# A change to a kernel

A Trainium2 kernel in Tile. Each change is traced through the code before it is run; then its result is given, and at the end why.

## The inputs

From the reference program:

~~~python
D_MODEL = 1024
BATCH = 1
SEQ = 512
DEPTH = 1
HEAD_DIM = 64
ATTN_SCALE = HEAD_DIM ** -0.5
SWA_Q_HEADS = 8
SWA_KV_HEADS = 2
SWA_GROUP = SWA_Q_HEADS // SWA_KV_HEADS
SWA_WINDOW = 128
SWA_BLOCK = 128
MOBA_HEADS = 8
MOBA_BLOCK = 256
MOBA_TOPK = 3
MOBA_Q_CHUNK = 32
NUM_BUCKETS = 32
MAX_EXACT = NUM_BUCKETS // 2
MAX_DISTANCE = 2048
N_ATTN_HEADS = SWA_Q_HEADS + MOBA_HEADS
SWA_Q_W = SWA_Q_HEADS * HEAD_DIM
SWA_KV_W = SWA_KV_HEADS * HEAD_DIM
MOBA_W = MOBA_HEADS * HEAD_DIM
N_BRANCHES = 2
IN_WIDTHS = (SWA_Q_W, SWA_KV_W, SWA_KV_W, MOBA_W, MOBA_W, MOBA_W, D_MODEL, D_MODEL)
IN_TOTAL = SWA_Q_W + 2 * SWA_KV_W + 3 * MOBA_W + N_BRANCHES * D_MODEL
D_FF = 4 * D_MODEL
N_MOD = 6
RMS_EPS = 1e-6
DEPTH_2 = 2
N_EVEN = (DEPTH_2 + 1) // 2
N_ODD = DEPTH_2 // 2
MIX_W = D_MODEL
A_WIDTH = MIX_W // 2
A_GROUPS = 8
A_GDIM = A_WIDTH // A_GROUPS
CHUNK = 128
B_WIDTH = MIX_W // 2
B_HEADS = 8
B_HDIM = B_WIDTH // B_HEADS
QBLOCK = 128
C_HEADS = 4
C_V = MIX_W // C_HEADS
def setup_inputs(seed=0):
    out = dict(first_inputs(seed))
    for name, value in second_inputs(seed + 1).items():
        if name != "x":
            out[name + "_2"] = value
    return out
def setup_inputs(seed=0):
    import zlib
    import numpy as np
    out = dict(_drawn_inputs(seed))
    spreads = {}
    factors = {'norm1_g': 7.591,
     'norm2_g': 2.879,
     'attn_sinks': 64.0,
     'sg_ln_g_2': 4.029,
     'sg_ln_b_2': 8.0,
     'sb_q_norm_g_2': 6.675,
     'sb_k_norm_g_2': 6.704,
     'od_conv_b_2': 8.0,
     'od_i_b_2': 64.0,
     'od_out_norm_g_2': 3.662}
    for name, (base, spread) in spreads.items():
        noise = np.random.default_rng([zlib.crc32(name.encode()), seed]).standard_normal(out[name].shape)
        drawn = base * np.exp(spread * noise) if base else spread * noise
        out[name] = jnp.asarray(drawn.astype(out[name].dtype))
    for name, factor in factors.items():
        out[name] = (out[name] * factor).astype(out[name].dtype)
    return out
~~~

## The kernel

This version passes the check below. Parts that the changes do not touch are left out, as marked.

~~~python
import math
from contextlib import ExitStack
import numpy as np
import concourse.bacc as bacc
import concourse.bass as bass
import concourse.tile as tile
from concourse import mybir
from concourse.bass_utils import run_bass_kernel_spmd
F32 = mybir.dt.float32
F32R = mybir.dt.float32r
I32 = mybir.dt.int32
AF = mybir.ActivationFunctionType
OP = mybir.AluOpType
PSUM = bass.MemoryType.PSUM
DRAM = bass.MemoryType.DRAM
NT = 512
P = 128
HALVES = slice(0, NT // 2), slice(NT // 2, NT)
D = 1024
KT = 8
# ... lines 21 to 28 left out
OFF = 16
# ... lines 30 to 44 left out
class Weave:
    def __init__(self, B):
        self.B, self.t, self.tasks, self.on = B, 0.0, [], False
        self.banks = [0.0] * 3
    def placed(self, ins, out, x):
# ... lines 50 to 53 left out
        for _, c in x.ap[1:]:
# ... lines 55 to 59 left out
    def spawn(self, gen):
        self.tasks.append([gen, 0.0])
    def ready(self):
        for task in self.tasks:
            nb = self.due(task)
            if nb is not None and nb <= self.t:
                return task
        return None
    def due(self, task):
        nb = task[1]() if callable(task[1]) else task[1]
        return None if nb is None else max(nb, self.banks[0])
    def run(self, fill):
        self.on = True
        fill = iter(fill)
        more = True
        while more or self.tasks:
            task = self.ready()
            if task is not None:
# ... lines 78 to 81 left out
            elif more:
# ... lines 83 to 89 left out
        self.on = False
    def skip(self):
        times = [self.due(task) for task in self.tasks]
        self.t = max(self.t, min(v for v in times if v is not None))
class Build:
    def __init__(self, nc, tc, ctx, a, out, dbg=None):
        self.nc, self.tc, self.a, self.out, self.dbg = nc, tc, a, out, dbg
        self.ctx = ctx
        self.weave = Weave(self)
        self.lean = False
        pool = lambda **k: ctx.enter_context(tc.tile_pool(**k))
        self.cn = pool(name="cn", bufs=1)
        self.xp = pool(name="xp", bufs=1)
        self.ap = pool(name="ap", bufs=1)
        self.wp = pool(name="wp", bufs=1)
        self.sm = pool(name="sm", bufs=1)
        self.ps = pool(name="ps", bufs=1, space=PSUM)
        self.dr = pool(name="dr", bufs=1, space=DRAM)
        self.gap(self.sm, 16)
    def gap(self, pool, n):
        self.nc.vector.memset(pool.tile([P, n], F32, name="gap"), 0.0)
    def dump(self, name, ap):
        if self.dbg is not None and name in self.dbg:
            self.nc.sync.dma_start(self.dbg[name], ap)
    def vec(self, name, j=0, n=1):
        o, w = VEC[name]
        return self.vecs[:, o + j:o + j + n]
# ... lines 117 to 140 left out
    def acc(self):
        return self.ps.tile([P, NT], F32, name="acc", bufs=3)
    def pm2(self):
        return self.ps.tile([P, NT], F32, name="pm", bufs=3)
    def pg(self):
        return self.ps.tile([P, NT], F32, name="pg", bufs=1)
    def pmisc(self):
        self.weave.banks = self.weave.banks[1:] + [self.weave.t + BANK]
# ... lines 149 to 166 stand in the diff
        self.weave.placed(self.nc.tensor.matmul(out, w, x, start=start, stop=stop), out, x)
    def tr(self, out, x):
        self.weave.placed(self.nc.tensor.transpose(out, x, self.ident[:x.shape[0], :x.shape[0]]), out, x)
    def mm3(self, acc, wh, wl, xh, xl, start, stop):
        mm = self.mm
        mm(acc, wh, xh, start=start, stop=False)
        mm(acc, wh, xl, start=False, stop=False)
        mm(acc, wl, xh, start=False, stop=stop)
    def gemm_t(self, *args, **kw):
        for _ in self.gemm_t_steps(*args, **kw):
            pass
# ... lines 178 to 189 stand in the diff
            apart = last is not None and ms == [len(srcs) - 1]
            for c in HALVES if apart or (halves and m == 0) else (slice(0, NT),):
                if apart and c.start:
                    accs = [self.acc()]
                if c.start and not apart:
                    lag = (0, 3, 6)
                steps = sorted((i + lag[b], b, i) for i in range(kt) for b in range(len(ms)))
                if late is not None and m == 0:
                    steps = sorted((i >= late, b, i) for i in range(kt) for b in range(len(ms)))
                for _, b, i in steps:
                    k = ks[i]
                    while xs[k] is None:
                        yield "wait"
                    s = slice(k * P, k * P + P)
                    h, l = ws[b]
                    self.mm3(accs[b][:, c], h[:, s], l[:, s], xs[k][0][:, c], xs[k][1][:, c], i == 0, i == kt - 1)
                    yield
                if apart:
                    last(c, accs[0])
            for i, acc in zip(ms, accs):
                if not apart:
                    evac(i, acc)
            m += len(ms)
    def gemm_n_steps(self, srcs, xs, evac):
        accs = [self.acc() for _ in range(3)] + [self.pg()]
        mm = self.mm
        for b in range(4):
            h, l = self.load_w(srcs[b], pool_l=self.lean)
            for i in range(4):
                t = slice(i * P, i * P + P)
                for kk in range(2):
                    k = 2 * b + kk
                    s = slice(kk * NT, kk * NT + NT)
                    xh, xl = xs[k]
                    mm(accs[i], xh[:, t], h[:, s], start=(k == 0), stop=False)
                    mm(accs[i], xl[:, t], h[:, s], start=False, stop=False)
                    mm(accs[i], xh[:, t], l[:, s], start=False, stop=(k == KT - 1))
                    yield
        for i in range(4):
            evac(i, accs[i])
    def act_hl(self, k):
        return (self.ap.tile([P, NT], F32R, name=f"aH{k}"), self.ap.tile([P, NT], F32R, name=f"aL{k}"))
    def split(self, hl, src):
        nc = self.nc
        nc.scalar.activation(hl[0], src, AF.Copy)
        nc.vector.tensor_tensor(hl[1], src, hl[0], op=OP.subtract)
    def rsqrt(self, out, a, eps):
# ... lines 237 to 244 left out
        for _ in range(3):
# ... lines 246 to 248 left out
    def sumsq(self, src, k, tag="ssq", scale=1.0, apart=False):
        nc = self.nc
        if k == 0:
            s = self.sm.tile([P, NT], F32, name=tag, bufs=1)
            nc.scalar.activation(s, src, AF.Square, scale=scale)
            self.cur[tag] = s
        else:
            q = self.sm.tile([P, NT], F32, name="sq", bufs=2)
            nc.scalar.activation(q, src, AF.Square, scale=scale)
            if apart:
                return q
            nc.vector.tensor_tensor(self.cur[tag], self.cur[tag], q, op=OP.add)
    def mean_rows(self, *parts, pool=None):
        ps = (pool or self.pg)()
        for i, q in enumerate(parts):
            self.mm(ps, self.colD.to_broadcast([P, P]), q, start=(i == 0), stop=(i == len(parts) - 1))
        return ps
    def rstd_rows(self, ms, name="R"):
        nc = self.nc
        R = self.sm.tile([P, NT], F32, name=name, bufs=1)
        nc.scalar.activation(R, ms, AF.Ln, bias=self.eps)
        nc.scalar.activation(R, R, AF.Exp, scale=-0.5)
        return R
    def cols_of(self, R, pool=None):
        nc = self.nc
        pc = (pool or self.pg)()
        for i in range(4):
            self.mm(pc[:, i:i + 1], R[0:1, i * P:i * P + P], self.ones[0:1, 0:1], start=True, stop=True)
# ... lines 277 to 279 left out
    def modulate(self, x, k, R, A, shift, hl=None, c=slice(0, NT)):
        nc = self.nc
        h, l = hl or self.act_hl(k)
        t = self.tmp()[:, c]
        nc.vector.scalar_tensor_tensor(t, x[:, c], A[:, k:k + 1], R[:, c], op0=OP.mult, op1=OP.mult)
        b = shift[:, k:k + 1]
        nc.scalar.activation(h[:, c], t, AF.Identity, bias=b)
        nc.vector.scalar_tensor_tensor(l[:, c], t, b, h[:, c].bitcast(F32), op0=OP.add, op1=OP.subtract)
        return h, l
    def split_gain(self, x, k, g):
        nc = self.nc
        h, l = self.act_hl(k)
        nc.scalar.activation(h, x, AF.Copy, scale=g)
        nc.vector.scalar_tensor_tensor(l, x, g, h.bitcast(F32), op0=OP.mult, op1=OP.subtract)
# ... lines 294 to 296 left out
        B = Build(nc, tc, ctx, a, out, dbg)
        B.cur = {}
# ... lines 299 to 301 left out
def block_one(B):
    nc, tc, a = B.nc, B.tc, B.a
    with ExitStack() as st:
        at = st.enter_context(tc.tile_pool(name="at", bufs=1))
        nc.scalar.preload_act_table_set("natural_log_exp_and_others")
        B.tmp = lambda: at.tile([P, NT], F32, name="s2", bufs=16)
        X = []
        for k in range(KT):
            t = B.xp.tile([P, NT], F32, name="X", bufs=8)
# ... lines 311 to 353 left out
                r = B.wp.tile([P, 1024], F32, name="wraw", bufs=4)
# ... lines 355 to 373 left out
        ms = B.pmisc()
        for k in range(KT):
            q = at.tile([P, NT], F32, name="s2", bufs=16)
# ... lines 377 to 382 left out
        R = B.rstd_rows(ms)
# ... lines 384 to 386 left out
        s2 = lambda dt=F32R: at.tile([P, NT], dt, name="s2", bufs=16)
        xt = lambda: B.xp.tile([P, NT], F32R, name="X", bufs=8)
# ... lines 389 to 412 left out
        H = []
        ws = [B.load_w(w_in[m], pool_h=True) for m in range(3)]
# ... lines 415 to 417 left out
        accs = [B.acc() for _ in range(3)] + [B.pg(), B.pout(), B.pmisc()]
# ... lines 419 to 447 left out
        def qk(j):
            hl = []
            def evac(i, acc):
# ... lines 451 to 456 left out
        ms = [None] * 8
# ... lines 458 to 465 left out
        def ev_ya(j, acc):
            ms[j] = B.xp.tile([P, NT], F32, name="X", bufs=8)
# ... lines 468 to 471 left out
        def ev_yb(j, acc):
# ... lines 473 to 475 left out
            hl = (s2(), s2())
            B.split(hl, ms[j])
            MG[j] = hl
        X = []
        def load_x(m):
            t = B.xp.tile([P, NT], F32, name="X", bufs=8)
# ... lines 482 to 484 left out
        def ev_o(m, acc):
# ... lines 486 to 488 left out
            if m == 6:
                end["q"] = B.sm.tile([P, NT], F32, name="sq", bufs=2)
                B.tmp = lambda: at.tile([P, NT], F32, name="gt", bufs=4)
                for c in HALVES:
                    W.spawn(norm2(c))
        end = {"H": [None] * KT, "R": B.sm.tile([P, NT], F32, name="R", bufs=1)}
# ... lines 495 to 509 left out
        def half(c, ks=range(KT)):
            for k in ks:
                end["H"][k] = B.modulate(X[k], k, end["R"], A2, mod[:, 24:32], end["H"][k], c)
        def norm2_end(c, ps):
            R = end["R"][:, c]
# ... lines 515 to 518 left out
        def steps():
# ... lines 520 to 535 left out
            yield from B.gemm_t_steps([a["w_out"][m] for m in range(8)], MG, ev_o, group=3, pool_l=(6, 7),
                                      last=ev_last)
# ... lines 538 to 543 left out
        B.lean = False
# ... lines 545 to 547 left out
        B.X = X
    with ExitStack() as st:
        hp = st.enter_context(tc.tile_pool(name="hp", bufs=1))
        at = hp
        B.tmp = lambda: hp.tile([P, NT], F32, name="hd", bufs=22)
        H = end["H"]
# ... lines 554 to 566 left out
    return bass.AP(tensor=t.tensor, offset=t.offset + P - 1, ap=[t.ap[0], [P, 4], [-1, P]])
# ... lines 568 to 576 left out
    B.strip = B.dr.tile([16, 640], F32, name="strip")
# ... lines 578 to 583 left out
def bias_tile(B, at, h, off, n):
    t = B.strip
    bt = at.tile([P, NT], F32, name="bt", bufs=4)[:, :n]
    src = bass.AP(tensor=t.tensor, offset=t.offset + h * 640 + off, ap=[[1, P], [1, n]])
    B.nc.scalar.dma_start(bt, src)
    return bt
class Attention:
    def __init__(self, B, at):
        self.B, self.at, self.W = B, at, B.weave
        self.free = {"S": 3, "PT": 3}
        self.when, self.pts = {}, {}
        self.start = self.po = 0.0
# ... lines 596 to 604 left out
    def head(self, key, h, b, q, k, strip, spans, qk_banks, pt_banks, times, sink=None):
        B, at, W, free = self.B, self.at, self.W, self.free
# ... lines 607 to 618 left out
        for bank in qk_banks:
# ... lines 620 to 627 left out
            for i in bank:
                n = spans[i][1] - spans[i][0]
                S[i] = big[:, o:o + n]
                nc.vector.tensor_tensor_reduce(out=S[i], in0=scores[i], in1=bias[:, nb - n:], scale=1.0,
                                               scalar=-3e38 if sink is None else sink, op0=OP.add, op1=OP.max,
                                               accum_out=mx[:, i:i + 1])
                o += n
            if bank is not qk_banks[-1]:
                yield W.t
        nc.vector.tensor_scalar(nm, mx, -1.0, None, op0=OP.mult)
        for bank in qk_banks:
            for i in bank:
                nc.scalar.activation(S[i], S[i], AF.Exp, bias=nm[:, i:i + 1], accum_out=sm[:, i:i + 1])
        if sink is not None:
# ... lines 642 to 651 left out
        for bi, bank in enumerate(pt_banks):
            ps, w = B.pmisc(), 0
            for kt in bank:
                qs = [i for i in range(4) if spans[i][0] <= kt * P < spans[i][1]]
                for i in qs:
                    c = kt * P - spans[i][0]
# ... lines 658 to 660 left out
                res[kt] = (pt[:, o + w - n:o + w], qs[0] * P)
            if bi % 2 == 0:
                nc.scalar.activation(pt[:, o:o + w], ps[:, :w], AF.Copy)
# ... lines 664 to 666 left out
            if bank is not pt_banks[-1]:
# ... lines 668 to 670 left out
    def ready(self, kind, j, *needs):
        def f():
# ... lines 673 to 675 left out
            return max([self.po] + [t for _, t in heads] + [self.when[n] for n in needs])
        return f
    def done(self, po, res, j):
        B, at = self.B, self.at
        hl = (at.tile([P, NT], F32R, name="oh", bufs=8), at.tile([P, NT], F32R, name="oh", bufs=8))
        B.split(hl, flip_blocks(po))
        self.free["PT"] += 2
        self.po = self.W.t + 2.0
        yield self.W.t + 1.8
        res[j] = hl
    def swa_pair(self, j, va, res):
        B = self.B
        yield self.ready("a", j, "va")
        po = B.pout()
        for i in range(4):
            for kt in range(max(0, i - 1), i + 1):
                for b in range(2):
                    pt, q0 = self.pts["a", j, b][0][kt]
                    B.mm(po[64 * b:64 * b + 64, i * P:i * P + P], va[:, kt, 64 * b:64 * b + 64],
                         pt[:, i * P - q0:i * P + P - q0], start=(kt == max(0, i - 1)), stop=(kt == i))
        yield from self.done(po, res, j)
    def moba_pair(self, j, vb, res):
        B = self.B
        yield self.ready("b", j, "vb", "wa")
        po = B.pout()
        for kt in range(4):
            for b in range(2):
                h = 2 * j + b
                pt, q0 = self.pts["b", j, b][0][kt]
                B.mm(po[64 * b:64 * b + 64, q0:NT], vb[kt][:, 64 * h:64 * h + 64], pt, start=(kt == 0), stop=(kt == 3))
        yield from self.done(po, res, j)
def mlp(B, hp, w1, w2, H, upd, group=1, pool_l=(), during=None, mid=None, last=None):
    nc = B.nc
    for c in range(4):
        hs = []
        def ev(m, acc):
            r = hp.tile([P, NT], F32, name="rl", bufs=3)
            nc.scalar.activation(r, acc, AF.Relu)
            nc.vector.tensor_tensor(r, r, acc, op=OP.mult)
            hl = (hp.tile([P, NT], F32R, name="hd", bufs=22), hp.tile([P, NT], F32R, name="hd", bufs=22))
            B.split(hl, r)
            hs.append(hl)
        first = dict(group=group, pool_l=pool_l, halves=during is not None) if c == 0 else {}
        for i, _ in enumerate(B.gemm_t_steps([w1[c * 8 + m] for m in range(8)], H, ev, **first)):
            B.weave.on = bool(first) and during is not None and i < 24
            if B.weave.on:
                during(i)
        if mid is not None and c == 0:
            mid()
        B.gemm_t([w2[c * 8 + m] for m in range(8)], hs, lambda m, acc: upd(m, acc, c == 3),
                 last=last if c == 3 else None)
def block_two(B):
    nc, tc, a, X = B.nc, B.tc, B.a, B.X
    with ExitStack() as st:
        ev = st.enter_context(tc.tile_pool(name="ev", bufs=1))
        gg = B.cn.tile([P, 8], F32, name="gg")
# ... lines 732 to 776 stand in the diff
        l = lp.tile([P, w], F32R, name=ln, bufs=bufs)[:, o:o + n]
        self.B.split((h, l), src)
        return h, l
    def weights(self, w, p):
        B, hp, nc = self.B, self.hp, self.B.nc
        r = []
        for b in range(2):
            t = B.wp.tile([P, 1024], F32, name="wraw", bufs=4)
# ... lines 785 to 791 stand in the diff
        add(nc.vector, r[1][:, a], r[1][:, a], r[1][:, b])
        add(nc.vector, eb[:, b], eb[:, a], r[1][:, b])
        v = (hp, "vH", hp, "vL", 3, 1024, 0)
        aw = self.hl(r[1], v)
        add(nc.vector, r[0][:, b], r[0][:, b], eb[:, b])
        eb = self.hl(eb, v)
        c = self.hl(r[0][:, b], (hp, "uH", hp, "uL", 2, 512, 0))
        cut = lambda hl, c: tuple(t[:, c] for t in hl)
        return {1: cut(u, a), 2: cut(u, b), 5: cut(aw, a), 4: cut(aw, b), 7: cut(eb, a), 6: cut(eb, b), 3: c}
    def mm(self, ps, u, q, i):
        s = slice(i * P, i * P + P)
        h, l = u[q]
# ... lines 804 to 869 stand in the diff
            nc.scalar.activation(R2, R2, AF.Exp, scale=-1.0)
        def upd(m, acc, last):
            t = B.sm.tile([P, NT], F32, name="sq", bufs=2)
            nc.vector.tensor_tensor(t, acc, R2, op=OP.mult)
            nc.vector.tensor_tensor(X[m], X[m], t, op=OP.add)
            if last and layer == 0:
                B.sumsq(X[m], m)
                B.dump(f"x4_{m}", X[m])
            if last and layer == 1:
                nc.sync.dma_start(B.out[:, m, :], X[m])
        def end(c, acc):
            t = B.sm.tile([P, NT], F32, name="sq", bufs=2)[:, c]
            nc.vector.tensor_tensor(t, acc[:, c], R2[:, c], op=OP.mult)
            nc.vector.tensor_tensor(X[7][:, c], X[7][:, c], t, op=OP.add)
            nc.sync.dma_start(B.out[:, 7, c], X[7][:, c])
# ... lines 885 to 896 stand in the diff
    nc, a, X = B.nc, B.a, B.X
    w = a["ev_in"]
    s2 = lambda: ev.tile([P, NT], F32, name="s2", bufs=16)
    gqk = B.cn.tile([P, 1], F32, name="gqk")
    nc.vector.tensor_tensor(gqk, B.vec("qg"), B.vec("kg"), op=OP.mult)
    nc.vector.tensor_scalar(gqk, gqk, 0.125, None, op0=OP.mult)
    qs, ks = [None] * 4, [None] * 4
    W = B.weave
    when, row = {}, {}
    def stats():
        l1 = B.sm.tile([P, NT], F32, name="sq", bufs=2)
        m2 = B.sm.tile([P, NT], F32, name="sq", bufs=2)
        R = B.sm.tile([P, NT], F32, name="R", bufs=1)
        er = ev.tile([P, NT], F32, name="er")
        yield W.t + 3.0
        ms = B.mean_rows(B.cur["ssq"], pool=B.pmisc)
        mf = B.mean_rows(B.cur["ssf"], pool=B.pmisc)
        nc.scalar.activation(l1, ms, AF.Ln, bias=B.eps)
        nc.scalar.activation(m2, l1, AF.Exp, scale=-1.0)
# ... lines 916 to 920 left out
        nc.scalar.activation(R, R, AF.Exp, scale=-0.5)
        nc.scalar.activation(l1, l1, AF.Exp, scale=-0.5)
# ... lines 923 to 925 left out
        for k in range(KT):
            nc.vector.scalar_tensor_tensor(X[k], X[k], B.vec("fg", k), l1, op0=OP.mult, op1=OP.mult)
            B.dump(f"xf_{k}", X[k])
    def ev_qk(m, acc):
        t = s2()
        nc.scalar.activation(t, acc, AF.Copy)
        sq = ev.tile([P, NT], F32, name="ge", bufs=3)
        nc.scalar.activation(sq, acc, AF.Square)
        W.spawn(norm_qk(m, t, sq))
    def norm_qk(m, t, sq):
# ... lines 936 to 938 left out
        ps = B.pmisc()
        B.mm(ps, B.cst("hsel"), sq)
# ... lines 941 to 943 left out
        nc.scalar.activation(g, g, AF.Exp, scale=-0.5)
# ... lines 945 to 947 left out
        else:
            nc.vector.tensor_tensor(t, t, g, op=OP.mult)
            ks[j] = t
        when["qk", m] = W.t + 3.5
    vs = []
    def ev_v(i, acc):
        t = s2()
        nc.scalar.activation(t, acc, AF.Copy, scale=row["rc"][:, i:i + 1])
        vs.append(t)
        when["v", i] = W.t + 1.0
    def gelu(t):
        g = ev.tile([P, NT], F32, name="ge", bufs=3)
        c = math.sqrt(2.0 / math.pi)
        nc.scalar.activation(g, t, AF.Square)
# ... lines 962 to 966 left out
        nc.scalar.activation(g, g, AF.Exp, scale=-1.0)
# ... lines 968 to 970 left out
    for t, n in ((lng, "ln_g"), (lnb, "ln_b")):
        s = a[n]
        nc.scalar.dma_start(t, bass.AP(tensor=s.tensor, offset=s.offset, ap=[[0, P], [1, NT]]))
# ... lines 974 to 979 left out
    def ev_vg(i, acc):
        t = s2()
        nc.scalar.activation(t, acc, AF.Copy, scale=row["rc"][:, i:i + 1])
# ... lines 983 to 989 left out
        nc.scalar.activation(rs, rs, AF.Exp, scale=-0.5)
        nc.vector.tensor_scalar(t, t, mv[:, 0:1], rs, op0=OP.subtract, op1=OP.mult)
        nc.gpsimd.tensor_tensor(t, t, lng, op=OP.mult)
        nc.gpsimd.tensor_tensor(t, t, lnb, op=OP.add)
        vg.append(t)
        when["vg"] = W.t + 12.0
    ys, Y = [None] * 8, [None] * 8
    def ev_u(m, acc):
        t = s2()
# ... lines 999 to 1001 left out
    def gate(j, u):
        yield W.t + 7.0
        yield lambda: when.get("vg")
        ps = B.pmisc()
        for n in range(4):
            for b in range(2):
                g = 2 * j + b
                B.mm(ps[64 * b:64 * b + 64, n * P:n * P + P], vg[n][:, 64 * g:64 * g + 64], sgw[:, g, :])
# ... lines 1010 to 1013 left out
        B.dump(f"ya_{j}", u)
        ys[j] = u
        split_y()
    free = {"hl": 2, "z": 3, "start": 0.0}
    def stick_pair(j):
# ... lines 1019 to 1022 left out
        po = B.pout()
        for i in range(4):
            for b in range(2):
                h = 2 * j + b
                A, o = As[b][0], STICK[i]
                B.mm(po[64 * b:64 * b + 64, i * P:NT], vs[i][:, 64 * h:64 * h + 64], A[:, o:o + NT - i * P],
                     start=(i == 0), stop=(i == 3))
        t = ev.tile([P, NT], F32, name="oT", bufs=4)
        nc.scalar.activation(t, po, AF.Copy)
        ys[4 + j] = t
        B.dump(f"yb_{j}", t)
        split_y()
        free["z"] += 2
    def stick_head(j, b, As):
        need = ("qk", 2 * j), ("qk", 2 * j + 1)
        def may():
            if free["hl"] and free["z"] and all(n in when for n in need):
# ... lines 1040 to 1042 left out
        free["hl"] -= 1
        free["z"] -= 1
        r = slice(64 * b, 64 * b + 64)
# ... lines 1046 to 1049 left out
        at = []
        for c in range(3):
            stick_scores(B, ev, qs[j][r], ks[j][r], z, h, l, parts[c])
            at.append(W.t + LAT)
# ... lines 1054 to 1058 left out
        stick_weights(B, z, h, l, parts[2])
        free["hl"] += 1
        As[b] = z, W.t + 2.3
    def split_y():
        for k in range(KT):
            if when.get("H") and ys[k] is not None and Y[k] is None:
                Y[k] = B.act_hl(k)
# ... lines 1066 to 1071 stand in the diff
    def steps():
        yield from B.gemm_t_steps([w[8], w[12], w[9], w[13]], H, ev_qk, group=3)
        for op in ("v", 2, "g", 3):
            if op == "v":
                yield from B.gemm_n_steps([a["ev_v"][b] for b in range(4)], H, ev_v)
            elif op == "g":
                yield from B.gemm_n_steps([a["ev_vg"][b] for b in range(4)], H, ev_vg)
            else:
                j = int(op)
                yield from B.gemm_t_steps([w[8 + j], w[12 + j]], H, lambda m, acc: ev_qk(2 * j + m, acc))
        yield from B.gemm_t_steps([w[m] for m in range(4)], H, ev_u)
        when["H"] = True
        split_y()
        yield from B.gemm_t_steps([a["ev_out"][m] for m in range(8)], Y, ev_o, group=3, ks=(0, 1, 4, 5, 2, 6, 3, 7))
# ... lines 1086 to 1088 left out
    B.lean = True
    W.run(steps())
    B.lean = False
STICK = (0, 512, 1024, 896)
def stick_scores(B, ev, q, k, z, h, l, tiles):
# ... lines 1094 to 1096 left out
    c = slice(o0, o0 + w)
    ps = B.pmisc()
    for i in tiles:
        o = STICK[i] - o0
        B.mm(ps[:, o:o + NT - i * P], k[:, i * P:i * P + P], q[:, i * P:NT])
# ... lines 1102 to 1105 left out
    nc.scalar.activation(z[:, o0 + dg:o0 + w], ps[:, dg:w], AF.Copy)
# ... lines 1107 to 1111 left out
    nc.scalar.activation(h[:, c], e[:, :w], AF.Copy)
    nc.vector.tensor_tensor(l[:, c], e[:, :w], h[:, c], op=OP.subtract)
def stick_weights(B, z, h, l, tiles):
# ... lines 1115 to 1117 left out
    c = slice(o0, o0 + w)
    ps = B.pmisc()
    for i in tiles:
        b, n = STICK[i] - o0, NT - i * P
        for jt in range(i, 4):
            d, oj = (jt - i) * P, STICK[jt]
            wt = B.ntri if jt == i else B.nones
            for s in (h, l):
# ... lines 1126 to 1132 stand in the diff
    def norm():
        yield W.t + 5.0
        nc.scalar.activation(R, B.mean_rows(B.cur["ssq"], pool=B.pmisc), AF.Ln, bias=B.eps)
        nc.scalar.activation(R, R, AF.Exp, scale=-0.5)
        yield W.t + 2.5
        pc = B.pmisc()
        for i in range(4):
            B.mm(pc[:, i:i + 1], R[0:1, i * P:i * P + P], B.ones[0:1, 0:1])
        nc.vector.tensor_copy(rc, pc[:, 0:4])
    w = a["od_in"]
    s2 = lambda: od.tile([P, NT], F32, name="s2", bufs=8)
    rows = od.tile([36, NT], F32, name="grow")
    Fc = od.tile([4, NT], F32, name="Fc")
    rm = od.tile([36, NT], F32, name="rm")
    Mr = od.tile([4, NT], F32, name="Mr")
    cols = od.tile([P, 4, 36], F32, name="gcol")
    mrows = B.dr.tile([4, NT], F32, name="mrows")
    def ev_g(acc):
        nc.vector.tensor_tensor(rows, acc[0:36], R[0:36], op=OP.mult)
        nc.vector.tensor_scalar(rows, rows, B.vec("gateb")[0:36], None, op0=OP.add)
        f = rows[32:36]
        e = od.tile([P, NT], F32, name="th", bufs=2)
# ... lines 1155 to 1157 left out
        nc.vector.scalar_tensor_tensor(Fc, f, 0.0, e[32:36], op0=OP.min, op1=OP.subtract)
        nc.vector.tensor_tensor_scan(Fc, B.ones[0:4, 0:1].to_broadcast([4, NT]), Fc, 0.0, op0=OP.mult, op1=OP.add)
        nc.vector.memset(rm, 0.0)
        nc.vector.tensor_tensor(rm[0:4], rows[0:4], Fc, op=OP.subtract)
        nc.vector.tensor_tensor_scan(Mr, rm[0:4], rm[0:4], 0.0, op0=OP.max, op1=OP.max)
        nc.vector.tensor_tensor(Fc, Fc, Mr, op=OP.add)
        nc.scalar.activation(rm[32:36], Fc, AF.Exp, scale=-1.0)
        yield W.t + 8.0
        ps = B.pmisc()
# ... lines 1167 to 1170 left out
        B.dump("odM", Mr)
    ong = od.tile([P, 8], F32, name="ong5")
    nc.vector.tensor_scalar(ong, B.vec("ong", 0, 8), 0.5, None, op0=OP.mult)
    qc, kc, vv = [None] * 4, [None] * 4, [[None] * 4, [None] * 4]
    def ev_c(m, acc):
        j, isk = m // 2, m % 2
        ch = j + 4 * isk
        p = od.tile([P, NT + 64], F32, name="cp", bufs=2)
        nc.gpsimd.memset(p[:, 0:3], 0.0)
        nc.vector.tensor_tensor(p[:, 3:NT + 3], acc, R, op=OP.mult)
        y = s2()
        nc.scalar.activation(y, p[:, 3:NT + 3], AF.Identity, bias=B.vec("convb", ch), scale=B.vec("convw", 3 * 8 + ch))
        for tap in (2, 1, 0):
            nc.vector.scalar_tensor_tensor(y, p[:, tap:tap + NT], B.vec("convw", tap * 8 + ch), y, op0=OP.mult, op1=OP.add)
        th = od.tile([P, NT], F32, name="th", bufs=2)
        nc.scalar.activation(th, y, AF.Tanh, scale=0.5)
        nc.vector.scalar_tensor_tensor(y, th, 1.0, y, op0=OP.add, op1=OP.mult)
        (kc if isk else qc)[j] = y
    order = []
    for j in range(4):
        order += [w[j], w[4 + j]]
    gw = od.tile([P, KT, 32], F32, name="gw")
    B.gap(od, 40)
    nc.scalar.dma_start(gw.rearrange("p a b -> p (a b)"), a["od_gate"])
    nc.vector.tensor_tensor(gw, gw, B.vec("mixg", 8, 8)[:, :, None].to_broadcast([P, KT, 32]), op=OP.mult)
    def gates():
        yield W.t + 6.0
        pa = B.pmisc()
        for k in range(KT):
            g = slice(32 * (k % 4), 32 * (k % 4) + 32)
            B.mm(pa[g], gw[:, k], B.X[k], start=k < 4, stop=k >= 4)
        part = od.tile([P, NT], F32, name="th", bufs=2)
        nc.scalar.activation(part, pa, AF.Copy)
        yield W.t + 1.5
        pa = B.pmisc()
        B.mm(pa[0:36], B.cst("gsel"), part)
        yield from ev_g(pa)
    def ev_v(c, i, acc):
        t = od.tile([P, 576], F32, name="v", bufs=8)[:, :514].rearrange("p (a b) -> p a b", a=2)
        nc.gpsimd.memset(t[:, :, 256:257], 1.0)
        nc.scalar.activation(t[:, :, 0:256], acc.rearrange("p (a b) -> p a b", a=2), AF.Copy, scale=rc[:, i:i + 1])
        vv[c][i] = t
    def steps():
        yield from B.gemm_t_steps(order, H, ev_c, group=3, pool_l=(0, 1, 3, 4, 5))
        for c in range(2):
            yield from B.gemm_n_steps([a["od_v"][c * 4 + b] for b in range(4)], H, lambda i, acc: ev_v(c, i, acc))
    W.spawn(norm())
    W.spawn(gates())
    W.run(steps())
    cs = 0.25 * 128 ** -0.5
    off = (0, 512, 1024, 896)
    ys = []
    for h in range(4):
        wt = od.tile([P, 1280], F32, name="W", bufs=2)
        mb = od.tile([P, NT], F32, name="mb", bufs=2)
        nc.scalar.dma_start(mb, bass.AP(tensor=mrows.tensor, offset=mrows.offset + h * NT, ap=[[0, P], [1, NT]]))
        for i in range(4):
            n, o = NT - i * P, off[i]
            e = od.tile([P, NT], F32, name="tw", bufs=3)
            nc.vector.tensor_scalar(e[:, :n], mb[:, i * P:], cols[:, i, h:h + 1], 0.0, op0=OP.subtract, op1=OP.max)
            nc.scalar.activation(e[:, :n], e[:, :n], AF.Exp, scale=-1.0)
            nc.gpsimd.tensor_tensor(e[:, :P], e[:, :P], B.cst("causal"), op=OP.mult)
            ps = B.pmisc()
            B.mm(ps[:, :n], kc[h][:, i * P:i * P + P], qc[h][:, i * P:], start=True, stop=True)
            nc.vector.scalar_tensor_tensor(wt[:, o:o + n], ps[:, :n], cs, e[:, :n], op0=OP.mult, op1=OP.mult)
        num = od.tile([P, 4, 257], F32, name="num", bufs=2)
        msq = B.sm.tile([P, 4], F32, name="msq", bufs=2)
        for t in range(4):
            ps = B.pmisc()
            for i in range(t + 1):
                o = off[i] + (t - i) * P
                B.mm(ps[:, :257], wt[:, o:o + P], vv[h // 2][i][:, h % 2, :], start=(i == 0), stop=(i == t))
            nc.scalar.activation(num[:, t, :], ps[:, :257], AF.Copy)
            sq = od.tile([P, 256], F32, name="sq", bufs=1)
            nc.scalar.activation(sq, ps[:, :256], AF.Square, accum_out=msq[:, t:t + 1])
# ... lines 1246 to 1251 left out
        nc.vector.scalar_tensor_tensor(q, msq, 1.0 / 256, q, op0=OP.mult, op1=OP.add)
        y = B.sm.tile([P, 4], F32, name="oy", bufs=2)
        B.rsqrt(y, q, 1e-37)
        for t in range(4):
            nc.scalar.activation(num[:, t, :256], num[:, t, :256], AF.Copy, scale=y[:, t:t + 1])
        for f in range(2):
# ... lines 1258 to 1265 stand in the diff
        g = od.tile([P, NT], F32, name="th", bufs=2)
        nc.vector.tensor_tensor(g, acc, R, op=OP.mult)
# ... lines 1268 to 1277 stand in the diff
def blk_t(w):
    k, n = w.shape
    kt = min(k // P, KT)
    c = k // (kt * P)
    return np.ascontiguousarray(
        w.reshape(c, kt, P, n // P, P).transpose(0, 3, 2, 1, 4).reshape(c * (n // P), P, kt * P))
# ... lines 1284 to 1316 left out
def layout(ins):
# ... lines 1318 to 1323 left out
    two = lambda v: np.concatenate([v, v]).reshape(P, 1)
    d["vecs"] = np.ascontiguousarray(np.concatenate([
        cols(f["c"], 8), cols(f["ada_b"], 48), cols(f["norm1_g"], 8), cols(f["norm2_g"], 8), cols(f["final_g"], 8),
        cols(f["mix_norm_g_2"], 16), cols(f["mlp_norm_g_2"], 16), two(f["sb_q_norm_g_2"][0]), two(f["sb_k_norm_g_2"][0]),
        cols(f["od_conv_w_2"][0], 32), cols(f["od_conv_b_2"], 8), cols(f["od_out_norm_g_2"], 8),
        np.broadcast_to(f["attn_sinks"], (P, 8)), gateb], axis=1))
    d["x"] = np.ascontiguousarray(f["x"][0].T.reshape(KT, P, NT).transpose(1, 0, 2))
    w = f["ada_w"][0]
    d["ada"] = np.ascontiguousarray(w[:, :2048].reshape(KT, P, 2, 8, P).transpose(3, 1, 0, 2, 4).reshape(8, P, 2048))
# ... lines 1333 to 1340 left out
    d["w1"] = blk_t(f["w_mlp_in"][0])
# ... lines 1342 to 1359 left out
    d["od_gate"] = np.ascontiguousarray(g.reshape(KT, P, 32).transpose(1, 0, 2).reshape(P, 256))
    d["od_out"] = blk_t(f["od_w_out_2"][0])
    return d
def kernel(**inputs):
# ... lines 1364 to 1366 left out
    out = nc.dram_tensor("out", (P, KT, NT), F32, kind="ExternalOutput").ap()
# ... lines 1368 to 1373 left out
~~~

## The check

Each version is built for the chip and then run in the instruction-level simulator with its race detector on. The run must end, and the outputs must be finite and agree with the reference within bounds. A version can fail by a data race, a semaphore race, a deadlock, NaN or inf, wrong values, a read of memory that it has not written, or a refusal by the build. The simulator fills memory that was never written with NaN and refuses most reads of bytes that still belong to an earlier tile. Tile gives a tile its slot at its first write; tiles of one tag take their slots in the order in which the code first writes them, while other ready work may be reordered; a deadlock over slots is found when the kernel is built.

## Change 1, to the kernel above

~~~diff
--- before.py
+++ after.py
@@ -149,18 +149,18 @@
         return self.ps.tile([P, NT], F32, name="pm", bufs=3)
     def pout(self):
         return self.ps.tile([P, NT], F32, name="po", bufs=1)
-    def load_w(self, src, n=1024, pools=None, pool_h=False, pool_l=False):
+    def load_w(self, src, n=1024, pools=None, pool_h=False, pool_l=False, off=0):
         nc = self.nc
         (hp, hn, hb), (lp, ln, lb) = pools or ((self.wp, "wH", 3), (self.wp, "wL", 3))
         r = self.wp.tile([P, 1024], F32, name="wraw", bufs=4)
         nc.sync.dma_start(r[:, :n], src)
         w = 1024 if pools else 1024 + 64
-        h = hp.tile([P, w], F32R, name=hn, bufs=hb)
+        h = hp.tile([P, w], F32R, name=hn, bufs=hb)[:, off:]
         if pool_h:
             nc.gpsimd.tensor_scalar(h[:, :n], r[:, :n], 1.0, 0.0, op0=OP.mult, op1=OP.add)
         else:
             nc.scalar.activation(h[:, :n], r[:, :n], AF.Copy)
-        l = lp.tile([P, w], F32R, name=ln, bufs=lb)
+        l = lp.tile([P, w], F32R, name=ln, bufs=lb)[:, off:]
         (nc.gpsimd if pool_l else nc.vector).tensor_tensor(l[:, :n], r[:, :n], h[:, :n], op=OP.subtract)
         return h, l
     def mm(self, out, w, x, start=True, stop=True):
@@ -178,12 +178,12 @@
     def gemm_n(self, *args):
         for _ in self.gemm_n_steps(*args):
             pass
-    def gemm_t_steps(self, srcs, xs, evac, group=1, kt=KT, pool_l=(), ks=None, halves=False, last=None, late=None):
+    def gemm_t_steps(self, srcs, xs, evac, group=1, kt=KT, pool_l=(), ks=None, halves=False, last=None, late=None, shift=()):
         m = 0
         while m < len(srcs):
             g = group if m == 0 else 1
             ms = list(range(m, min(m + g, len(srcs))))
-            ws = [self.load_w(srcs[i], kt * P, pool_l=i in pool_l or self.lean) for i in ms]
+            ws = [self.load_w(srcs[i], kt * P, pool_l=i in pool_l or self.lean, off=OFF if i in shift else 0) for i in ms]
             accs = [self.acc() for _ in ms]
             lag = (0, 0, 3)
             ks = ks or range(kt)
@@ -732,45 +732,58 @@
         nc.vector.tensor_tensor(gg, B.vec("fg", 0, 8), B.vec("mixg", 0, 8), op=OP.mult)
         H = [B.split_gain(X[k], k, gg[:, k:k + 1]) for k in range(KT)]
         even_mixer(B, ev, H)
-    sq_mlp(B, 0)
+    with ExitStack() as st:
+        sq_mlp(B, 0, st.enter_context(tc.tile_pool(name="yp0", bufs=1)))
+    st1 = ExitStack()
+    yp = st1.enter_context(tc.tile_pool(name="yp1", bufs=1))
     with ExitStack() as st:
         od = st.enter_context(tc.tile_pool(name="od", bufs=1))
         H = [B.split_gain(X[k], k, B.vec("mixg", 8 + k)) for k in range(KT)]
-        Y = odd_mixer(B, od, H)
-        def od_o(m, acc):
-            nc.vector.tensor_tensor(X[m], X[m], acc, op=OP.add)
-            B.sumsq(X[m], m)
-            B.dump(f"x5_{m}", X[m])
-        B.gemm_t([a["od_out"][m] for m in range(8)], Y, od_o, group=3)
-    sq_mlp(B, 1)
+        Y = odd_mixer(B, od, yp, H)
+    def od_o(m, acc):
+        nc.vector.tensor_tensor(X[m], X[m], acc, op=OP.add)
+        B.sumsq(X[m], m)
+        B.dump(f"x5_{m}", X[m])
+    B.gemm_t([a["od_out"][m] for m in range(8)], Y, od_o, group=3)
+    with st1:
+        sq_mlp(B, 1, yp)
 class Pairs:
-    def __init__(self, B, hp, X, gain):
-        self.B, self.hp = B, hp
+    def __init__(self, B, hp, yp, X, w, gain):
+        self.B, self.hp, self.yp = B, hp, yp
         nc = B.nc
+        self.u0 = [B.load_w(w[b], off=OFF) for b in range(2)]
+        g = [hp.tile([P, 4, NT], F32R, name=n) for n in ("gH", "gL")]
+        self.t, self.x1, self.x2 = [], [], []
+        for i in range(4):
+            t = hp.tile([P, 1024], F32, name="rl", bufs=4)
+            for b, hl in enumerate(((g[0][:, i], g[1][:, i]), B.act_hl(2 * i))):
+                u = t[:, b * NT:b * NT + NT]
+                nc.scalar.activation(u, X[2 * i + b], AF.Copy, scale=gain(2 * i + b))
+                B.split(hl, u)
+                (self.x1, self.x2)[b].append(hl)
+            self.t.append(t)
+    def sums(self):
+        B, hp, nc = self.B, self.hp, self.B.nc
         lo, hi = HALVES
         self.x = []
-        g = [hp.tile([P, 4, NT // 2], F32R, name=n) for n in ("gH", "gL")]
-        tmp = lambda: hp.tile([P, 1024], F32, name="rl", bufs=4)
+        cut = lambda hl, c: tuple(t[:, c] for t in hl)
         for i in range(4):
-            t1, t2, e, f = [t[:, c] for t in (tmp(), tmp()) for c in (slice(0, NT), slice(NT, 2 * NT))]
-            for t, k in ((t1, 2 * i), (t2, 2 * i + 1)):
-                nc.scalar.activation(t, X[k], AF.Copy, scale=gain(k))
-            x11 = g[0][:, i], g[1][:, i]
-            B.split(x11, t1[:, lo])
+            t1, t2 = self.t[i][:, :NT], self.t[i][:, NT:]
+            ef = self.hidden()
+            e, f = ef[:, :NT], ef[:, NT:]
             nc.vector.tensor_tensor(e[:, lo], t1[:, lo], t1[:, hi], op=OP.subtract)
             swap = lambda t: bass.AP(tensor=t.tensor, offset=t.offset + NT // 2, ap=[t.ap[0], [-(NT // 2), 2], [1, NT // 2]])
             nc.vector.tensor_tensor(f.rearrange("p (a b) -> p a b", a=2), swap(t2), swap(t1), op=OP.subtract)
-            b = B.act_hl(2 * i)
-            B.split(b, t2)
             nc.vector.scalar_tensor_tensor(e[:, hi], e[:, lo], -1.0, t2[:, hi], op0=OP.mult, op1=OP.subtract)
             nc.vector.tensor_tensor(f[:, hi], f[:, lo], f[:, hi], op=OP.subtract)
             eh = B.act_hl(2 * i + 1)
             B.split(eh, e)
             fh = tuple(hp.tile([P, NT], F32R, name=f"f{n}{i}") for n in "HL")
             B.split(fh, f)
-            cut = lambda hl, c: tuple(t[:, c] for t in hl)
-            self.x.append({1: x11, 2: cut(b, lo), 3: cut(b, hi), 5: cut(eh, lo), 6: cut(eh, hi),
-                           7: cut(fh, lo), 4: cut(fh, hi)})
+            self.x.append({1: cut(self.x1[i], lo), 2: cut(self.x2[i], lo), 3: cut(self.x2[i], hi),
+                           5: cut(eh, lo), 6: cut(eh, hi), 7: cut(fh, lo), 4: cut(fh, hi)})
+    def hidden(self, dt=F32):
+        return self.yp.tile([P, 1024], dt, name="hd", bufs=8)
     def hl(self, src, ring):
         (hp, hn, lp, ln, bufs, w, o), n = ring, src.shape[1]
         h = hp.tile([P, w], F32R, name=hn, bufs=bufs)[:, o:o + n]
@@ -785,7 +798,7 @@
             nc.sync.dma_start(t, w[2 * p + b])
             r.append(t)
         a, b = slice(0, 512), slice(512, 1024)
-        eb = hp.tile([P, 1024], F32, name="eb", bufs=2)
+        eb = hp.tile([P, 1024], F32, name="eb", bufs=1)
         add = lambda eng, out, x, y: eng.tensor_tensor(out, x, y, op=OP.add)
         add(nc.vector, eb[:, a], r[0][:, a], r[1][:, a])
         u = self.hl(r[0], (B.wp, "wH", B.wp, "wL", 3, 1024 + 64, OFF))
@@ -804,66 +817,57 @@
         xh, xl = self.x[i][q]
         self.B.mm3(ps, h[:, s], l[:, s], xh, xl, i == 0, i == 3)
     def done(self, r, hs, p):
-        nc = self.B.nc
-        for c, sign in ((slice(0, NT), 1.0), (slice(NT, 2 * NT), -1.0)):
-            nc.scalar.activation(r[:, c], r[:, c], AF.Relu, scale=sign)
-        nc.scalar.activation(r, r, AF.Square)
-        h, l = (self.hp.tile([P, 1024], F32R, name="hd", bufs=8) for _ in range(2))
+        self.B.nc.scalar.activation(r, r, AF.Square)
+        h, l = self.hidden(F32R), self.hidden(F32R)
         self.B.split((h, l), r)
         for n in range(2):
             c = slice(n * NT, n * NT + NT)
             hs[2 * p + n] = h[:, c], l[:, c]
-    def pair(self, w, p, hs, opening=False):
+    def opening(self, w, hs):
+        B, nc = self.B, self.B.nc
+        accs = [B.acc() for _ in range(2)]
+        for i in range(4):
+            for b, x in enumerate((self.x1[i], self.x2[i])):
+                s = slice((4 * b + i) * P, (4 * b + i) * P + P)
+                for acc, (h, l) in zip(accs, self.u0):
+                    B.mm3(acc, h[:, s], l[:, s], x[0], x[1], i == b == 0, i == 3 and b == 1)
+        r = self.hp.tile([P, 1024], F32, name="rl", bufs=4)
+        for n in range(2):
+            nc.scalar.activation(r[:, n * NT:n * NT + NT], accs[n], AF.Relu)
+        self.done(r, hs, 0)
+    def pair(self, w, p, hs):
         B, nc = self.B, self.B.nc
         half = NT // 2
         lo, hi = slice(0, half), slice(half, NT)
         u = self.weights(w, p)
-        pm, z = B.pm2, (B.pg, B.pout)[p % 2]
-        if opening:
-            pairs = {}
-            ps = {q: bank()[:, lo] for q, bank in ((1, pm), (2, pm), (6, pm), (7, z), (5, B.acc), (3, B.acc), (4, B.acc))}
+        x, y, z, v = B.pm2(), B.pm2(), (B.pg, B.pout)[p % 2](), B.acc()
+        ps = {1: x[:, lo], 7: x[:, hi], 2: y[:, lo], 6: y[:, hi], 5: z[:, lo], 3: v[:, lo], 4: v[:, hi]}
+        for q in (1, 2, 6, 7, 5, 3, 4):
             for i in range(4):
-                for q in (1, 2, 6, 7, 5, 3, 4):
-                    self.mm(ps[q], u, q, i)
-        else:
-            x, y, z, v = pm(), pm(), z(), B.acc()
-            pairs = {2: y, 3: v}
-            ps = {1: x[:, lo], 7: x[:, hi], 2: y[:, lo], 6: y[:, hi], 5: z[:, lo], 3: v[:, lo], 4: v[:, hi]}
-            for q in (1, 2, 6, 7, 5, 3, 4):
-                for i in range(4):
-                    self.mm(ps[q], u, q, i)
+                self.mm(ps[q], u, q, i)
         r = self.hp.tile([P, 1024], F32, name="rl", bufs=4)
         at = lambda a, n=1: r[:, a * half:(a + n) * half]
         two = lambda t: t.rearrange("p (a b) -> p a b", b=half)
         twice = lambda t: t[:, None, :].to_broadcast([P, 2, half])
-        def add(out, x, q, q2=None):
-            if q2 is None:
-                nc.vector.tensor_tensor(out, x, ps[q], op=OP.add)
-            elif q in pairs:
-                nc.vector.tensor_tensor(out, x, pairs[q], op=OP.add)
-            else:
-                for n, k in enumerate((q, q2)):
-                    nc.vector.tensor_tensor(out[:, n * half:n * half + half], x[:, n * half:n * half + half], ps[k], op=OP.add)
+        add = lambda out, a, b: nc.vector.tensor_tensor(out, a, b, op=OP.add)
         nc.scalar.activation(at(3), ps[1], AF.Copy)
-        if opening:
-            add(at(0), at(3), 2)
-            add(at(1), at(3), 6)
-        else:
-            nc.vector.tensor_tensor(two(at(0, 2)), twice(at(3)), two(y), op=OP.add)
-        add(at(2), at(1), 7)
+        add(two(at(0, 2)), twice(at(3)), two(y))
+        add(at(2), at(1), ps[7])
         out = bass.AP(tensor=r.tensor, offset=r.offset + half, ap=[r.ap[0], [2 * half, 2], [1, half]])
-        nc.vector.tensor_tensor(out, two(at(1, 2)), twice(ps[5]), op=OP.add)
-        add(at(1, 2), at(1, 2), 3, 4)
+        add(out, two(at(1, 2)), twice(ps[5]))
+        add(at(1, 2), at(1, 2), v)
+        for n, sign in enumerate((1.0, -1.0)):
+            c = slice(n * NT, n * NT + NT)
+            nc.scalar.activation(r[:, c], r[:, c], AF.Relu, scale=sign)
         self.done(r, hs, p)
-def sq_mlp(B, layer):
+def sq_mlp(B, layer, yp):
     nc, tc, a, X = B.nc, B.tc, B.a, B.X
     w1, w2 = a[f"mlp1_{layer}"], a[f"mlp2_{layer}"]
     with ExitStack() as st:
         hp = st.enter_context(tc.tile_pool(name=f"hq{layer}", bufs=1))
         B.weave.on = True
         B.lean = False
-        M = Pairs(B, hp, X, lambda k: B.vec("mlpg", 8 * layer + k))
-        B.gap(hp, 16)
+        M = Pairs(B, hp, yp, X, w1, lambda k: B.vec("mlpg", 8 * layer + k))
         R2 = B.sm.tile([P, NT], F32, name="R", bufs=1)
         def norm():
             nc.scalar.activation(R2, B.mean_rows(B.cur["ssq"]), AF.Ln, bias=B.eps)
@@ -885,12 +889,14 @@
         for c in range(4):
             hs = [None] * 8
             w = w1[c * 8:c * 8 + 8]
-            for p in range(4):
-                M.pair(w, p, hs, c == 0 and p == 0)
             if c == 0:
+                M.opening(w, hs)
                 norm()
+                M.sums()
+            for p in range(c == 0, 4):
+                M.pair(w, p, hs)
             for _ in B.gemm_t_steps([w2[c * 8 + m] for m in range(8)], hs, lambda m, acc: upd(m, acc, c == 3),
-                                    group=3, late=6, last=end if layer and c == 3 else None):
+                                    group=3, late=6, last=end if layer and c == 3 else None, shift=(7,) if c < 3 else ()):
                 pass
         B.weave.on = False
 def even_mixer(B, ev, H):
@@ -1066,6 +1072,7 @@
                 nc.scalar.activation(Y[k][0], ys[k], AF.Copy)
                 (nc.gpsimd if k in (0, 1, 4, 5) else nc.vector).tensor_tensor(Y[k][1], ys[k], Y[k][0], op=OP.subtract)
     def ev_o(m, acc):
+        B.lean = False
         nc.vector.tensor_tensor(X[m], X[m], acc, op=OP.add)
         B.sumsq(X[m], m)
         B.dump(f"x3_{m}", X[m])
@@ -1126,7 +1133,7 @@
                 B.mm(ps[:, b + d:b + n], wt, s[:, oj:oj + n - d], start=(jt == i and s is h), stop=(jt == 3 and s is l))
     nc.vector.tensor_tensor(z[:, c], z[:, c], ps[:, :w], op=OP.add)
     nc.scalar.activation(z[:, c], z[:, c], AF.Exp)
-def odd_mixer(B, od, H):
+def odd_mixer(B, od, yp, H):
     nc, a, W = B.nc, B.a, B.weave
     R = B.sm.tile([P, NT], F32, name="R", bufs=1)
     rc = B.sm.tile([P, 4], F32, name="rc", bufs=2)
@@ -1258,8 +1265,8 @@
             po = B.pout()
             for t in range(4):
                 B.tr(po[:, t * P:t * P + P], num[:, t, f * P:f * P + P])
-            Y = od.tile([P, NT], F32, name="yt", bufs=8)
-            nc.scalar.activation(Y, po, AF.Copy, scale=ong[:, 2 * h + f:2 * h + f + 1])
+            Y = yp.tile([P, 1024], F32R, name="hd", bufs=8)
+            nc.scalar.activation(Y[:, NT:].bitcast(F32), po, AF.Copy, scale=ong[:, 2 * h + f:2 * h + f + 1])
             ys.append(Y)
     res = []
     def ev_og(m, acc):
@@ -1268,10 +1275,11 @@
         tanh = nc.scalar.activation(g, g, AF.Tanh, scale=0.5)
         if m == 7:
             B.exp_table(tanh)
-        nc.vector.scalar_tensor_tensor(ys[m], g, 1.0, ys[m], op0=OP.add, op1=OP.mult)
-        B.dump(f"oy_{m}", ys[m])
-        hl = (od.tile([P, NT], F32R, name="s2", bufs=8), od.tile([P, 576], F32R, name="v", bufs=8)[:, :NT])
-        B.split(hl, ys[m])
+        h, y = ys[m][:, :NT], ys[m][:, NT:].bitcast(F32)
+        nc.vector.scalar_tensor_tensor(y, g, 1.0, y, op0=OP.add, op1=OP.mult)
+        B.dump(f"oy_{m}", y)
+        hl = h, ys[m][:, NT:]
+        B.split(hl, y)
         res.append(hl)
     B.gemm_t([w[8 + m] for m in range(8)], H, ev_og)
     return res
~~~

### Trace

1. The hunks, in order.
- `load_w`: new `off`; `h`, `l` are viewed from column `off` of the `wH`/`wL` tiles, 1088 wide.
- `gemm_t_steps`: `shift` picks `off=OFF` (16) per block.
- `block_two`: new pools `yp0`, `yp1`; `od` closes before the `od_out` product.
- `Pairs.__init__`: loads `u0` (two `wH`/`wL` slots); `gH`/`gL` grow to `[P,4,512]`; four `rl` tiles are kept in `self.t`. The differences move to `sums()`, written to `hd` tiles of `yp`, `bufs=8`.
- `weights`: `eb` goes from 2 buffers to 1.
- `done`, `opening`, `pair`: `hd` comes from `yp`; new `opening` uses two `acc` banks and one `rl` tile; the Relu moves into the callers.
- `sq_mlp`: takes `yp`, drops the gap; order for `c == 0` is `opening`, `norm`, `sums`, pairs 1 to 3; `shift=(7,)`.
- `ev_o`: `B.lean = False`.
- `odd_mixer`, `ev_og`: `Y` lives in `hd` tiles of `yp1`, split in place.

2. Offset views. Does `[:, off:]` leave the tile? With `off = 16`, `n = 1024`, columns 16 to 1039 of 1088 are written and `h[:, s]` for `k = 7` reads 912 to 1039. The start is byte 64, aligned for 4-byte elements. In bounds and written.

3. Values of `opening`. `s = (4 * b + i) * P`: for `i = 0`, blocks 0 and 4 meet `X[0]`, `X[1]`; for `i = 3`, blocks 3 and 7 meet `X[6]`, `X[7]`. The passing `pair` joins `cut(u, a)` block `i` with `X[2i]` and `cut(u, b)` block `i` with `X[2i+1]`, the same pairing.
Is the second block's sign right without `scale=-1`? Name the halves of `r[0]` A, B and of `r[1]` C, D. Then `at(2)` is products 1+6+7+4. The coefficient of x1 low is A − (A+C+D) + D = −C, that of x2 low is −D, and the high terms cancel. So `pair` forms the negative product and undoes it with `sign = -1`; `opening` forms the positive one and needs plain Relu. `start` is true only at `i == b == 0`, and each `acc` tile has its own bank. The arithmetic agrees.

4. Slots of `rl`, `bufs=4`, layer 0. The constructor runs `t = hp.tile([P, 1024], F32, name="rl", bufs=4)` for `i = 0..3`. Each is first written by `nc.scalar.activation(u, X[2 * i + b], AF.Copy, ...)`, so t0 to t3 take slots 0 to 3. Their last readers are in `sums()`: `t1, t2 = self.t[i][:, :NT], self.t[i][:, NT:]`, read by the subtractions into `e` and `f`.
`opening` then makes a fifth: `r = self.hp.tile([P, 1024], F32, name="rl", bufs=4)`, first written by `nc.scalar.activation(r[:, n * NT:n * NT + NT], accs[n], AF.Relu)`. All four slots are held, so this write needs one of t0 to t3 released, which needs `sums()` to have read it. `sums()` is traced later, but ready work may be reordered. Can `sums()` run ahead of the Relu?

5. Order of `hd`, `bufs=8`, in `yp0`. First writes in code order:
- hd0, hd1: `h, l = self.hidden(F32R), self.hidden(F32R)` in `done`, called by `opening`, written by `self.B.split((h, l), r)`.
- hd2 to hd5: `ef = self.hidden()` for `i = 0..3`. `hidden` uses the same pool and the name `"hd"` for either dtype.
Tiles of one tag are first written in code order, so hd2 is not written before hd0 and hd1. For `i = 0` the first write of hd2 is `nc.vector.tensor_tensor(e[:, lo], t1[:, lo], t1[:, hi], op=OP.subtract)`, itself a reader of t0. The other readers of t0 in `sums()` also write into hd2. For `i = 1`, hd3 stands to t1 likewise, and for `i = 3`, hd5 to t3.
The chain: the Relu into `r` needs an `rl` slot; a slot needs some t released; each release needs a write into hd2 to hd5; those follow the write of hd0; hd0 is `activation(hl[0], src, AF.Copy)` of `r`, after the Square of `r`, after the Relu. Free `hd` slots exist, yet the order rule bars them. In the passing code each trip's two `rl` tiles were consumed within the constructor without touching `hd`. No printed line breaks this cycle, and it holds on every schedule.

6. Other rings, taken as if step 5 cleared. `u0` holds two of three `wH` slots until `opening` ends; pair 1 takes the third. `hd` for `c = 0`: 2 + 4 + 6 = 12 tiles; hd2 to hd5 are freed by their splits, leaving eight live for the `w2` product, equal to `bufs`. For `c = 1` the new `hd` tiles follow the `w2` matmuls, which need nothing from them. `eb` with one buffer: its readers are the add into `r[0][:, b]` and `self.hl(eb, v)`, both inside the same `weights` call, so it only serialises. `norm()` uses `pg` before pair 2 does, and is evacuated by its `Ln`.

7. Odd mixer. Eight `Y` tiles fill the eight `hd` slots of `yp1`, first written at `Y[:, NT:]`. `ev_og` updates `y` in place, `split` writes `h` into columns 0 to 511, then `l = y − h` over `y` element for element with full overlap. Both halves are written before `od_out` reads them, and that product frees them before layer 1. ScalarE reading `po` in PSUM and writing SBUF as fp32 is legal. Whether an fp32 view write into an `F32R` tile that a matmul later reads is refused, the Trainium skill does not say. Pools nest properly: `od` closes inside `yp1`, `hq1` opens inside it. Layer 1 repeats the cycle of step 5.

8. Space. Passing `hq`: g 8, rl 16, f 16, v 24, u 8, eb 8, hd 32 = 112 KiB. Now g 16, eb 4, hd 32 in `yp`: 116 KiB, less the 64-byte gap. The odd phase loses `yt` (16 KiB) and gains `yp1` (32 KiB), about 114 KiB, below the MLP phase. The printed lasting pools add xp 16, ap 32, wp 41.5 and at least 8 in `sm`, so the passing version already stood near 209.5 KiB. That is above the 208 KiB left after DMA scratch; since it passes, its limit lies higher, within the 224 KiB active. The `cn` tiles are left out, so the total cannot be formed; the growth is 4032 bytes.

9. `B.lean = False` in `ev_o` only moves later `l` subtractions from GpSimd to VectorE, all operands in SBUF. The removed gap memset carried no wait that any reader used.

10. Weighing. The slot cycle between `rl` and `hd` in steps 4 and 5 is certain from printed lines, arises in layer 0, and would be found when the kernel is built. A refusal for space is possible but rests on unseen lines; one for the fp32 view is possible too. Values and bounds check out. The forecast is a deadlock reported at build.

Verdict before the run: it deadlocks (chance of passing: 7 in 100).

### Result

The version deadlocked.

~~~text
DeadlockException: Deadlock detected!
Tile vH_8030 (needed by I-8032, InstActivation from kernel.py::234) is waiting for a slot of tag 'vH' (without tag= or offset=, a tile's tag is its name) of pool 'hq0' (bufs=3); all of that tag's slots are held by vH_7899, vH_7904, vH_8025.
Tile eb_8143 (needed by I-8144, InstTensorTensor from kernel.py::802) is waiting for a slot of tag 'eb' (without tag= or offset=, a tile's tag is its name) of pool 'hq0' (bufs=1); all of that tag's slots are held by eb_8017.
Tile rl_7823 (needed by I-7824, InstActivation from kernel.py::836) is waiting for a slot of tag 'rl' (without tag= or offset=, a tile's tag is its name) of pool 'hq0' (bufs=4); all of that tag's slots are held by rl_7736, rl_7745, rl_7754, rl_7763.
Tile wraw_8367 (needed by I-8368, InstDMACopy from kernel.py::156) is waiting for a slot of tag 'wraw' (without tag= or offset=, a tile's tag is its name) of pool 'wp' (bufs=4); all of that tag's slots are held by wraw_8139, wraw_8141, wraw_8271, wraw_8277.
Tile wH_8273 (needed by I-8274, InstActivation from kernel.py::162) is waiting for a slot of tag 'wH' (without tag= or offset=, a tile's tag is its name) of pool 'wp' (bufs=3); all of that tag's slots are held by wH_8019, wH_8145, wH_8267.
If the tiles on a line above must be live at the same time, raise bufs= for their tag or give some of them another tag.
  line 1376, in kernel: with tile.TileContext(nc) as tc:
~~~

## Trying a fix

Steps 4 and 5 found this cycle: `rl_7823` is the Relu output of `opening`, and `rl_7736`, `rl_7745`, `rl_7754`, `rl_7763` are `self.t`. The `vH`, `eb`, `wraw` and `wH` waits follow from it. The Relu output needs a slot that does not depend on `sums()`.

~~~diff
--- before.py
+++ after.py
@@ -832,5 +832,5 @@
                 for acc, (h, l) in zip(accs, self.u0):
                     B.mm3(acc, h[:, s], l[:, s], x[0], x[1], i == b == 0, i == 3 and b == 1)
-        r = self.hp.tile([P, 1024], F32, name="rl", bufs=4)
+        r = self.hidden()
         for n in range(2):
             nc.scalar.activation(r[:, n * NT:n * NT + NT], accs[n], AF.Relu)
~~~

The Relu output becomes the first `hd` tile, so it needs no `rl` slot. It and its split take three of eight `hd` slots, and `sums()` takes four more. The first `hd` tile is free after the split, so `hd` makes 13 tiles for `c == 0` with eight live at the end. In layer 1 the `od_out` product frees the `Y` tiles first. No space is added. The total space and the fp32 view of `Y` remain risks. Chance of passing: 77 in 100.

The patched version was refused by the build.

~~~text
DOES NOT COMPILE: [INTERNAL_ERROR] [NCC_INLA001] Unhandled exception with message: === BIR verification failed ===
Reason: Instruction output is consumed by FP32r matmult I-12313 but is not rounded to FP32r
Instruction: I-11686
Opcode: Activation
Instruction Source: (Activation: I-11686)Source Kernel "kernel:"File "kernel.py",line 1269
Output index: 0
Argument AP:
Access Pattern: [[1024,128],[1,512]]
Offset: 512
Memory Location: {hd_11685}@SB<0,108672>(128x4096)#Internal DebugInfo: <hd_11685||[128, 1024]>
[cut]
~~~

### A second try, on top of the first

The slot deadlock is gone, and a fault that it hid now shows. The message, cut after its first frames, names Activation I-11686 at line 1269, writing 512 elements at offset 512 of `hd_11685`: `nc.scalar.activation(Y[:, NT:].bitcast(F32), po, ...)`, which the change added. Those bytes later hold `l`, which the `od_out` product reads as FP32r. The later overwrite by `B.split` does not satisfy the verifier. The in-place `scalar_tensor_tensor` into `y` makes the same slip. An `F32R` output would round `y` before the split, so `y` needs its own fp32 tile. The `s2` ring fits: by head `h`, the score matmuls have released `2 * h + 2` of the eight `qc` and `kc` tiles, and `2 * h + 2` outputs need slots. Only `h` and `l` then belong in `hd`.

~~~diff
--- before.py
+++ after.py
@@ -1266,6 +1266,6 @@
             for t in range(4):
                 B.tr(po[:, t * P:t * P + P], num[:, t, f * P:f * P + P])
-            Y = yp.tile([P, 1024], F32R, name="hd", bufs=8)
-            nc.scalar.activation(Y[:, NT:].bitcast(F32), po, AF.Copy, scale=ong[:, 2 * h + f:2 * h + f + 1])
+            Y = s2()
+            nc.scalar.activation(Y, po, AF.Copy, scale=ong[:, 2 * h + f:2 * h + f + 1])
             ys.append(Y)
     res = []
@@ -1276,8 +1276,9 @@
         if m == 7:
             B.exp_table(tanh)
-        h, y = ys[m][:, :NT], ys[m][:, NT:].bitcast(F32)
+        y = ys[m]
         nc.vector.scalar_tensor_tensor(y, g, 1.0, y, op0=OP.add, op1=OP.mult)
         B.dump(f"oy_{m}", y)
-        hl = h, ys[m][:, NT:]
+        Y = yp.tile([P, 1024], F32R, name="hd", bufs=8)
+        hl = Y[:, :NT], Y[:, NT:]
         B.split(hl, y)
         res.append(hl)
~~~

Every write into an `hd` tile that a matmul reads now has an `F32R` output, and `y` keeps its full fp32 value until the split. The `s2` ring makes 16 tiles in eight slots, as in the passing kernel. The eight `hd` tiles of `yp1` fit `bufs=8`, and no space is added. A left-out use of `s2` or a refusal elsewhere would break it, and both seem unlikely. Chance of passing: 88 in 100.

The patched version passed the check.

The run confirms both patches together, on the simulator and not on a chip. They cure the deadlock and the refusal, and neither half of the second patch was tested alone. The change keeps its order and its eight `hd` buffers; only the in-place split of `Y` is given up. The message names only the Activation; that the in-place `scalar_tensor_tensor` would be refused as well is an inference. The remark on other uses of `s2` rested on left-out lines.

## Why change 1 failed

Two rules decide the case. The first is the check's own: tiles of one tag are first written in code order, so free `hd` slots could not let `sums()` run ahead. In the passing kernel each constructor trip's `rl` tiles were consumed without touching `hd`, and pair 0 came after the constructor, so its `rl` tile had a slot to wait for that could be freed.

The second is the build verifier's, as its message shows: an output consumed by an FP32r matmul has to be rounded to FP32r. It named a write that later writes replace in full, so a rounded last write was not enough. The passing kernel kept `y` in `yt` tiles of their own, and only `B.split` wrote the `s2` and `v` tiles that the `od_out` product read. An fp32 `hd` tile of its own is no such fault, even where an `F32R` tile later takes its slot: `sums()` and `opening` passed with theirs.

On a chip. The build stops while the instructions are being ordered, so no program exists and nothing reaches a chip.

The trace in hindsight. Steps 4 and 5 decided the first result, and the message confirmed the `rl` wait with its four holders.

Step 7 left open the fp32 view write into an `F32R` tile; the first try's run settled it as a refusal. Step 8 could not form the space total. The patched version adds no space to the change and passed, so the growth fits. The values of step 3 ran in the patched version and agreed with the reference within bounds. Step 6 lists the readers of `eb` incompletely: `add(nc.vector, eb[:, b], eb[:, a], r[1][:, b])` reads it too. That read is in the same `weights` call, so the step's conclusion stands.

To carry over. When a change keeps every slot of a tag live and then takes one more tile of it, check that the code freeing those slots can run first. It must not first-write a tile of another tag whose earlier tiles depend on the waiting one. When a change puts fp32 values into a tile that an FP32r matmul reads, check every write to that tile, not just the last. Writes to another tile that held the same slot earlier do not count.
